# A change to a kernel

A Trainium2 kernel in raw Bass. Each change is traced through the code before it is run; then its result is given, and at the end why.

## The inputs

From the reference program:

~~~python
D_MODEL = 1024
BATCH = 1
SEQ = 1024
DEPTH = 1
DEC_BATCH = 8
DEC_SEQ = 1
PAST_LEN = 8192
PAGE_SIZE = 128
D_ATTN = D_MODEL // 2
D_CONV = D_MODEL // 2
N_HEADS = 8
HEAD_DIM = D_ATTN // N_HEADS
N_KV_HEADS = N_HEADS
N_IDX_HEADS = 8
IDX_DIM = 64
TOPK_MAX = 256
CONV_W = 31
N_BUCKETS = 32
MAX_DISTANCE = 128
Q_BLOCK = 128
EPS = 1e-6
D_IN_PROJ = 2 * D_ATTN + 2 * N_KV_HEADS * HEAD_DIM + N_IDX_HEADS * IDX_DIM + IDX_DIM + N_IDX_HEADS + 3 * D_CONV
kernel_name = "hymba_dsa_conformer_decode_step"
_drawn_inputs = setup_inputs
def setup_inputs(seed: int = 0) -> dict:
    key = jax.random.key(seed)
    ks = jax.random.split(key, 20)
    n_pages = PAST_LEN // PAGE_SIZE
    n_phys = (DEC_BATCH * n_pages * 5) // 4
    nrm = jax.random.normal
    f32 = jnp.float32
    x_prompt = nrm(ks[0], (BATCH, SEQ, D_MODEL), f32)
    x_sample = nrm(ks[1], (DEC_BATCH, DEC_SEQ, D_MODEL), f32)
    cache_k = nrm(ks[2], (DEPTH, n_phys, PAGE_SIZE, N_KV_HEADS, HEAD_DIM), f32)
    cache_v = nrm(ks[3], (DEPTH, n_phys, PAGE_SIZE, N_KV_HEADS, HEAD_DIM), f32)
    cache_k_idx = nrm(ks[4], (DEPTH, n_phys, PAGE_SIZE, IDX_DIM), f32)
    state_conv = 0.5 * nrm(ks[5], (DEPTH, DEC_BATCH, CONV_W - 1, D_CONV), f32)
    page_table = jax.random.permutation(ks[6], n_phys)[:DEC_BATCH * n_pages].reshape(DEC_BATCH, n_pages).astype(jnp.int32)
    rel_bias = 0.5 * nrm(ks[7], (N_BUCKETS, N_HEADS), f32)
    norm_g = 1.0 + 0.05 * nrm(ks[8], (DEPTH, D_MODEL), f32)
    w_in = nrm(ks[9], (DEPTH, D_MODEL, D_IN_PROJ), f32) * (D_MODEL ** -0.5)
    q_norm_g = 1.0 + 0.05 * nrm(ks[10], (DEPTH, HEAD_DIM), f32)
    k_norm_g = 1.0 + 0.05 * nrm(ks[11], (DEPTH, HEAD_DIM), f32)
    dw_w = nrm(ks[12], (DEPTH, CONV_W, D_CONV), f32) * (CONV_W ** -0.5)
    dw_b = 0.02 * nrm(ks[13], (DEPTH, D_CONV), f32)
    ln_g = 1.0 + 0.05 * nrm(ks[14], (DEPTH, D_CONV), f32)
    ln_b = 0.02 * nrm(ks[15], (DEPTH, D_CONV), f32)
    w_out = nrm(ks[16], (DEPTH, D_ATTN + D_CONV, D_MODEL), f32) * ((D_ATTN + D_CONV) ** -0.5)
    return {'x_prompt': x_prompt, 'x_sample': x_sample, 'cache_k': cache_k, 'cache_v': cache_v,
            'cache_k_idx': cache_k_idx, 'state_conv': state_conv, 'page_table': page_table,
            'rel_bias': rel_bias, 'norm_g': norm_g, 'w_in': w_in, 'q_norm_g': q_norm_g,
            'k_norm_g': k_norm_g, 'dw_w': dw_w, 'dw_b': dw_b, 'ln_g': ln_g, 'ln_b': ln_b,
            'w_out': w_out}
def setup_inputs(seed=0):
    import zlib
    import numpy as np
    out = dict(_drawn_inputs(seed))
    spreads = {}
    factors = {'rel_bias': 3.054, 'q_norm_g': 8.0, 'dw_b': 5.588, 'ln_g': 3.714, 'ln_b': 8.0}
    for name, (base, spread) in spreads.items():
        noise = np.random.default_rng([zlib.crc32(name.encode()), seed]).standard_normal(out[name].shape)
        drawn = base * np.exp(spread * noise) if base else spread * noise
        out[name] = jnp.asarray(drawn.astype(out[name].dtype))
    for name, factor in factors.items():
        out[name] = (out[name] * factor).astype(out[name].dtype)
    return out
~~~

## The kernel

This version passes the check below. Parts that the changes do not touch are left out, as marked.

~~~python
import concourse.bass as bass
from concourse import mybir
F32 = mybir.dt.float32
BF16 = mybir.dt.bfloat16
U16 = mybir.dt.uint16
U32 = mybir.dt.uint32
I32 = mybir.dt.int32
ALU = mybir.AluOpType
ACT = mybir.ActivationFunctionType
AXX = mybir.AxisListType.X
P = 128
D = 1024
KC = D // P
SEQ = 1024
NT = SEQ // P
NB = 8
ROWS = SEQ + NB
H = 8
HD = 64
DA = H * HD
TOPK = 256
PAST = 8192
PAGE = 128
# ... lines 24 to 26 left out
CW = 31
# ... lines 28 to 30 left out
EPS = 1e-6
BAND = 2 * P
# ... lines 33 to 39 stand in the diff
    import numpy as np
    n = np.arange(0, PAST + 1)
# ... lines 42 to 91 left out
class PsumPlan:
    def __init__(self, nc, units):
        self.units = units
        self.fs = {u: nc.alloc_semaphore(f"psum_full_{u}") for u in units}
        self.ds = {u: nc.alloc_semaphore(f"psum_drained_{u}") for u in units}
# ... lines 97 to 99 left out
        before = [(self.ds[u], self.n[u]) for u in self.units if self.n[u] and self.units[u] & self.units[unit]]
# ... lines 101 to 103 left out
    def full(self, tag):
        u, n = self.at[tag]
        return self.fs[u], n
    def drained(self, tag):
        u, n = self.at[tag]
        return self.ds[u], n
    def fill_sem(self, tag):
        return self.fs[self.at[tag][0]]
    def drain_sem(self, tag):
        return self.ds[self.at[tag][0]]
def build(nc, offs, x_prompt, x_sample, cache_k, cache_v, cache_ki, state_conv, page_table, rel_bias, norm_g,
# ... lines 115 to 117 left out
    scd = nc.dram_tensor("decode_scores", [NB * PAST], F32, kind="Internal").ap()
    tpd = nc.dram_tensor("bias_rows", [H, P * FW], F32, kind="Internal").ap()
# ... lines 120 to 129 left out
    def sb(name, shape, dt, off=None):
        return nc.alloc_sbuf_tensor_at(name, shape, dt, offset=region(nbytes(shape, dt)) if off is None else off)
# ... lines 132 to 134 left out
    rV = region(NT * 512 * 4)
    rQI = region(4 * SEQ * 4)
    rGC = region(4 * SEQ * 4)
# ... lines 138 to 140 left out
    rTP = region(H * BAND * 4)
    rKV = region(8256)
# ... lines 143 to 147 left out
    sgj = sb("sgj", [P, 4, SEQ], BF16, rQK)
    qT = sb("qT", [P, 4, SEQ], F32, rQK)
    meq = sb("meq", [P, SEQ], BF16, rQK + 13408)
    lnsq = sb("lnsq", [P, 4, SEQ], F32, rQK)[:, :, 0:512]
# ... lines 152 to 158 stand in the diff
    drelu = sb("drelu", [P, 2, 512], F32, rGC + 8192)
    Qb = sb("Qb", [P, 4, 2, 4, 8], F32, rGC + 12288)
    Wb = sb("Wb", [P, 4, 4, 4], F32, rGC + 13312)
# ... lines 162 to 168 stand in the diff
    stN = sb("stN", [120, 2, 512], F32, rGC + 8192)
# ... lines 170 to 176 stand in the diff
    oneh = sb("oneh", [NBK, FW], F32, rSC)
    selnew = sb("selnew", [NB, P], F32, rSC + 1536)
    SC = sb("SC", [P, 4480], F32, rSC)
    kiT = sb("kiT", [P, SEQ], F32, rKI)
# ... lines 181 to 188 stand in the diff
    srow = sb("srow", [NB, 512], F32, rKV + 6176)
    KVr = sb("KVr", [P, 3, 512], F32, rKV)
# ... lines 191 to 207 left out
    def sk(name, shape, dt):
        o = kat[0]
        kat[0] += (nbytes(shape, dt) + 31) // 32 * 32
# ... lines 211 to 217 stand in the diff
    mcum = sb("mcum", [P, SEQ], U16, rQZ)
    rSD = region((SEG + 1) * 4)
# ... lines 220 to 226 left out
    ident = const("ident")
# ... lines 228 to 236 left out
    wI = sb("wI", [P, NT, 8], F32)
    sT = sb("sT", [P, 4, 4, NB], F32)
    sx = sb("sx", [P, 4, NB], F32)
# ... lines 240 to 259 left out
    dsc = sb("dsc", [P, 8], F32)
    ix = sk("ix", [P, 8, 16], F32)
# ... lines 262 to 277 left out
    def sc(i):
        a = sum((j + 1) * P for j in range(2, i))
        return SC[:, a:a + (i + 1) * P]
    ps = nc.alloc_psum_tensor("ps", [P, 8, 512], F32)
# ... lines 282 to 284 left out
    plan = PsumPlan(nc, units)
    bank = {u: min(b) for u, b in units.items()}
    def pt(tag):
        return ps[:, bank[plan.at[tag][0]], :]
    def pair_of(tag, n):
        b = bank[plan.at[tag][0]]
        return ps[:, b:b + 2, :].rearrange("p b n -> p (b n)")[:, 0:n]
    sem = nc.alloc_semaphore
# ... lines 293 to 309 left out
    ul_out = sem("ul_out")
    tp_out = sem("tp_out")
    tp_in = sem("tp_in")
# ... lines 313 to 316 left out
    ct_used = sem("ct_used")
    cleared = sem("cleared")
    qb_ready = sem("qb_ready")
    wb_ready = sem("wb_ready")
    snew_ready = sem("snew_ready")
# ... lines 322 to 328 stand in the diff
    cand_ready = sem("cand_ready")
    act_counted = sem("act_counted")
# ... lines 331 to 346 stand in the diff
    exp_done = sem("exp_done")
    pv_done = sem("pv_done")
# ... lines 349 to 359 left out
    THIRD = ROWS // 3
    PIECES = 12
    QI_PIECES = [2, 5, 8, 11, 0, 1, 3, 4, 6, 7, 9, 10]
    def piece_rows(m):
        a = m % 3 * THIRD
# ... lines 365 to 371 stand in the diff
    DVE_BLOCKS = (5, 3)
    NA = len(ACT_BLOCKS)
    DVE_CHUNKS = [0, 1, 2, 3]
    NTAP = len(DVE_CHUNKS) * CW
    K_FROM = 2
    AT = {"state": 16, "conv": 19, "mean": 21, "squares": 22, "variance": 25, "spread": 25, "silu": 26, "gate": 28,
          "own_flag": 28, "own_logit": 32, "logits": 33, "rows": 34, "exp": 36, "probs": 37, "columns": 38, "own_prob": 39,
          "own_value": 40, "mix": 57}
    V_AT = [42, 46, 50, 54]
    Y = [(t, half) for t in list(range(NT - 1, 0, -1)) + [NT, 0] for half in range(2)]
# ... lines 382 to 391 stand in the diff
    block.__enter__()
    @block.tensor
    def _(pe):
        seen = {}
        def wait(s, v):
            if seen.get(s.name, 0) < v:
                seen[s.name] = v
                pe.wait_ge(s, v)
        def begin(tag, unit):
            for s, v in plan.take(tag, unit):
                wait(s, v)
            return pt(tag)
        def mm(out, lhsT, rhs, start=True, stop=True):
            return nc.tensor.matmul(out, lhsT, rhs, start=start, stop=stop)
        def tr(out, in_, n=P):
            return nc.tensor.transpose(out, in_, ident[0:n, 0:n])
        wait(const_in, 16)
        for t in range(NT):
            wait(x_normed, t + 1)
            for half in range(2):
# ... lines 412 to 414 left out
                last.then_inc(plan.fill_sem(("xt", t, half)), 1)
# ... lines 416 to 419 left out
        last.then_inc(plan.fill_sem(("xt", NT, 0)), 1)
# ... lines 421 to 424 left out
        last.then_inc(plan.fill_sem("chw"), 1)
        ring = [0]
        def natural(g, t):
# ... lines 428 to 433 left out
            o = begin(("z", g, t), f"b{ring[0] % 4}")
            ring[0] += 1
# ... lines 436 to 446 stand in the diff
            last.then_inc(plan.fill_sem(("zt", g, m)), 1)
        def back_to_rows(g):
            for m in range(2, PIECES, 3):
                wait(*plan.drained(("zt", g, m)))
            o = begin(("z", g, NT), f"b{ring[0] % 4}")
            ring[0] += 1
            for c in range(4):
                last = tr(o[0:NB, c * P:(c + 1) * P], sx[:, c, :])
            last.then_inc(plan.fill_sem(("z", g, NT)), 1)
        def ki_transpose(t):
            wait(*plan.drained(("z", "kw", t)))
            o = begin(("kt", t), f"b{4 + t % 2}")
            tr(o[:, 0:P], kiN[:, t, :, :].rearrange("p a d -> p (a d)")).then_inc(plan.fill_sem(("kt", t)), 1)
        for t in range(NT + 1):
            natural("kw", t)
# ... lines 462 to 464 left out
        wait(small_in, 16 * 6)
# ... lines 466 to 481 stand in the diff
            for pb in range(4):
                for db in range(2):
                    for h in range(H):
                        a = (db * 8 + h) * 4
                        last = mm(o[32 * pb:32 * pb + 32, a:a + 4], srow[:, h * HD + db * 32:h * HD + db * 32 + 32],
                                  const("selpb", NB)[:, pb * 4:pb * 4 + 4])
            last.then_inc(plan.fill_sem("Qb"), 1)
            wait(wb_ready, 1)
            o = begin("Wb", "b5")
            mm(o[:, 0:16], wrep[:].rearrange("b a h -> b (a h)"), const("selpb", NB)).then_inc(plan.fill_sem("Wb"), 1)
        def own_score():
# ... lines 493 to 514 stand in the diff
            o = begin(("dw", n), "b7")
# ... lines 516 to 522 stand in the diff
                src = ct[:, ch % 4].rearrange("p (j d c) -> p d j c", d=2, c=32)
# ... lines 524 to 549 stand in the diff
            transposed("ga", m)
        for m in range(PIECES):
            transposed("gc", m)
        def equal_before():
            wait(made["equals_counted"], 1)
            o = begin("eqoff", "b6")
            mm(o[:, 0:1], const("strict"), dC[:, SEG:SEG + 1]).then_inc(plan.fill_sem("eqoff"), 1)
        def chosen_before():
            wait(made["chosen_counted"], 1)
            o = begin("off", "b7")
            mm(o[:, 0:1], const("strict"), dC[:, SEG:SEG + 1]).then_inc(plan.fill_sem("off"), 1)
        def rank_row(s):
            wait(made["rank_selectors"], 1)
# ... lines 563 to 565 left out
            mm(o[:, :], OH[r:r + 32, b % 2, tl * P:(tl + 1) * P], dM[r:r + 32, 0:SEG]).then_inc(plan.fill_sem(("gr", s)), 1)
        def rank_pages(q):
# ... lines 568 to 572 left out
            last.then_inc(plan.fill_sem(("pages", q)), 1)
        def norm_transpose(n):
# ... lines 575 to 581 left out
            last.then_inc(plan.fill_sem(("tr", g, t)), 1)
# ... lines 583 to 632 left out
        def scores(p):
# ... lines 634 to 638 left out
            L = (i + 1) * P
# ... lines 640 to 655 left out
            last.then_inc(plan.fill_sem(("pt", n, grp)), 1)
# ... lines 657 to 787 left out
    def _(act):
        def copy(out, in_, tag, scale=1.0, func=ACT.Copy):
            act.wait_ge(*plan.full(tag))
            nc.scalar.activation(out, in_, func, scale=scale).then_inc(plan.drain_sem(tag), 1)
# ... lines 792 to 795 left out
        for t in range(NT + 1):
            act.wait_ge(x_in[t], 16)
            src = xn[:, t, :] if t < NT else xs[:, :]
# ... lines 799 to 810 left out
        for t in range(NT + 1):
            tag = ("z", "kw", t)
            act.wait_ge(*plan.full(tag))
            if t < NT:
                nc.scalar.activation(kiN[:, t], pt(tag)[:, 0:HD].unsqueeze(1).broadcast_to([P, 2, HD]), ACT.Copy)
                nc.scalar.activation(wI[:, t, :], pt(tag)[:, HD:HD + 8], ACT.Copy, scale=8 ** -0.5).then_inc(plan.drain_sem(tag), 1)
            else:
                nc.scalar.activation(kiS[:, :], pt(tag)[0:NB, 0:HD], ACT.Copy)
                nc.scalar.activation(wS[:, :], pt(tag)[0:NB, HD:HD + 8], ACT.Copy, scale=8 ** -0.5).then_inc(plan.drain_sem(tag), 1)
# ... lines 820 to 823 left out
        def sample_row(g, func):
            j = ROW_GROUPS.index(g)
            if j == 1:
                act.wait_ge(snew_ready, 1)
            tag = ("z", g, NT)
            act.wait_ge(*plan.full(tag))
            nc.scalar.activation(srow[:, :], pt(tag)[0:NB, :], func).then_inc(plan.drain_sem(tag), 1)
            act.wait_ge(*plan.drained(tag))
            nc.scalar.activation(ss[0:NB, 15:16], ss[0:NB, 14:15], ACT.Copy).then_inc(srow_done, 1)
        def piece_out(g, m, dst, sdst, func):
            a, n = piece_rows(m)
            tag = ("zt", g, m)
            if n < THIRD:
# ... lines 837 to 860 stand in the diff
                act.wait_ge(scd_out[n // 2 % 2], 64 * (n // 4))
            nc.scalar.activation(sc16[n // 2 % 2][:, :, n % 2, :], pt(("dw", n))[0:16, :].rearrange("p (j c) -> p c j", c=32),
# ... lines 863 to 868 stand in the diff
            act.wait_ge(drelu_done, n + 1)
            nc.scalar.activation(ss[0:NB, 15:16], ss[0:NB, 14:15], ACT.Copy).then_inc(plan.drain_sem(("ds", n)), 1)
            if n >= 1:
# ... lines 872 to 906 stand in the diff
                else:
                    copy(V[:, m, :], pt(("z", g, m)), ("z", g, m))
            if g == "ga":
                a, n = piece_rows(m)
                piece_out(g, m, gaT[:, m // 3, a:a + n], sT[:, 2], ACT.Silu)
            if g == "gc":
# ... lines 913 to 918 stand in the diff
                s = sc(i)
# ... lines 920 to 928 left out
        def norm_out(n):
            g, t = NORMED[n]
            if t < NT:
                dst = kT if g == "k" else qT
                if n == NT + 1:
                    act.wait_ge(made["key_bias"], 1)
# ... lines 935 to 937 left out
                copy(dst[:, :, t * P:(t + 1) * P], pt(("tr", g, t)).rearrange("p (c n) -> p c n", c=4), ("tr", g, t),
                     scale=1.0 if g == "k" else -HD ** -0.5)
# ... lines 940 to 968 left out
        def exps(n):
            i, h = STEPS[n]
            L = (i + 1) * P
# ... lines 972 to 1007 left out
    def _(v):
        steps = [0]
        vec = nc.vector
# ... lines 1011 to 1036 left out
        for ch in range(8):
# ... lines 1038 to 1042 left out
        v.wait_ge(*plan.drained(("z", "kw", NT)))
        vec.tensor_copy(wrep[:], wS[:, :].unsqueeze(1).broadcast_to([NB, 16, 8])).then_inc(wb_ready, 1)
# ... lines 1045 to 1052 stand in the diff
            for m in range(lo, hi):
                c, j = DVE_CHUNKS[m // CW], m % CW
                if m == 0:
                    v.wait_ge(uzero_done, 1)
# ... lines 1057 to 1063 stand in the diff
                    ins = vec.tensor_scalar(acc_, src, chw[:, c, 0:1], chw[:, c, CW:CW + 1], ALU.mult, ALU.add)
# ... lines 1065 to 1081 stand in the diff
            src = pt("Qb")[r, 0:64].rearrange("p (d h a) -> p a d h", d=2, h=8)
            last = vec.tensor_copy(Qb[r, :, :, pb, :], src)
            if pb == 3:
                last.then_inc(plan.drain_sem("Qb"), 1)
# ... lines 1086 to 1088 left out
        vec.memset(dsc[:, 3:4], 0.0).then_inc(qb_ready, 1)
        v.wait_ge(*plan.full("Wb"))
        vec.tensor_tensor(Wb[:].rearrange("p a b c -> p b a c"), pt("Wb")[:, 0:16].rearrange("p (b a) -> p b a", b=4).unsqueeze(3).broadcast_to([P, 4, 4, 4]),
# ... lines 1092 to 1098 stand in the diff
        link(vec.tensor_tensor(sn[:, 0:8], sn[:, 0:8], wS[:, :], ALU.mult))
# ... lines 1100 to 1121 stand in the diff
            v.wait_ge(causal_done, i - 1)
        def count(op, against, first):
# ... lines 1124 to 1173 left out
        def mask(j):
            s = rows[j]
            L = s.shape[1]
# ... lines 1177 to 1186 left out
        vec.tensor_tensor_scan(dC[:], dE[:], dE[:], 0.0, ALU.add, ALU.max).then_inc(made["equals_counted"], 1)
# ... lines 1188 to 1193 left out
            vec.tensor_tensor_scan(dC[:], dM[:], dM[:], 0.0, ALU.add, ALU.max).then_inc(made["chosen_counted"], 1)
# ... lines 1195 to 1231 left out
            vec.tensor_copy(idx[:], acc).then_inc(made["cache_rows"], 1)
# ... lines 1233 to 1235 left out
            vec.tensor_copy(isn8[:], isnew[:, 8:16].unsqueeze(2).broadcast_to([P, 8, 8])).then_inc(made["own_key_flags"], 1)
# ... lines 1237 to 1239 left out
        def key_bias(h):
# ... lines 1241 to 1246 left out
        def norm(n):
# ... lines 1248 to 1256 left out
            if n >= 2:
                g2, t2 = NORMED[n - 2]
                if t2 < NT:
                    v.wait_ge(*plan.full(("tr", g2, t2)))
                if g2 == "k":
                    v.wait_ge(zn_out[n % 2], zn_stored(n - 2))
            vec.tensor_tensor(o, z, nrs[0:r, :].unsqueeze(2).broadcast_to([r, H, HD]), ALU.mult).then_inc(plan.drain_sem(("z", g, t)), 1)
            v.wait_ge(*plan.drained(("z", g, t)))
            gain = gqB[0:r, 0 if g == "k" else 1, :].unsqueeze(1).broadcast_to([r, H, HD])
            dst = zq[:, :].rearrange("p (h d) -> p h d", h=H) if (g, t) == ("q", NT) else o
            vec.tensor_tensor(dst, o, gain, ALU.mult).then_inc(zn_ready, 1)
        def center(n, tag, c_ap, w):
            v.wait_ge(*plan.full(("mn", tag)))
            m = pt(("mn", tag))[:, 0:w].unsqueeze(1).broadcast_to([P, 4, w])
            vec.tensor_tensor(c_ap, c_ap, m, ALU.subtract).then_inc(plan.drain_sem(("mn", tag)), 1)
            v.wait_ge(*plan.drained(("mn", tag)))
            vec.memset(dsc[:, 5:6], 0.0).then_inc(lnc, 1)
        def spread(tag, c_ap, w, r, t):
# ... lines 1275 to 1278 left out
            vec.tensor_tensor(c_ap, c_ap, r.unsqueeze(1).broadcast_to([P, 4, w]), ALU.mult).then_inc(plan.drain_sem(("vr", tag)), 1)
            v.wait_ge(*plan.drained(("vr", tag)))
            vec.memset(dsc[:, 6:7], 0.0).then_inc(lnn, 1)
        def gate(n, c_ap, g_ap, out):
            v.wait_ge(lna, n + 1)
# ... lines 1284 to 1291 stand in the diff
                chosen()
            if n == 1:
# ... lines 1294 to 1308 left out
            if n == 14:
                for half in range(2):
                    tag = ("vc", half)
                    v.wait_ge(*plan.full(tag))
                    vec.tensor_scalar(ss[:, 4 * half:4 * half + 4], pt(tag)[:, 0:4], EPS, None, ALU.add).then_inc(plan.drain_sem(tag), 1)
                    v.wait_ge(*plan.drained(tag))
                rsqrt(rst[:, 0:8], ss[:, 0:8], rtm[:, 0:8])
                vec.memset(dsc[:, 4:5], 0.0).then_inc(made["row_scales"], 1)
        def decode_piece(n):
            if n == 11:
# ... lines 1319 to 1324 left out
                vec.scalar_tensor_tensor(pn8[:, 0:8], pn8[:, 0:8], HD ** -0.5, rb0[:, :], ALU.mult, ALU.add).then_inc(made["own_logit"], 1)
# ... lines 1326 to 1438 left out
        def minimum(n):
            i, h = STEPS[n]
            L = (i + 1) * P
# ... lines 1442 to 1453 left out
            vec.tensor_tensor_reduce(out=Pm[:, n % 3, 0:L], in0=s, in1=m, scale=1.0, scalar=3.0e38, op0=ALU.add, op1=ALU.min,
                                     accum_out=mn[:, n % 4:n % 4 + 1]).then_inc(plan.drain_sem(("S", n)), 1)
# ... lines 1456 to 1471 left out
        for u in range(sum(1 for a in Y_ADD if a < len(STEPS)), len(Y)):
            residual(u)
# ... lines 1474 to 1480 stand in the diff
        def load_cached(n):
            for ch in range(4 * n, 4 * n + 4):
                if n == 0:
                    for t in range(NT):
                        for half in range(2):
                            g.wait_ge(*plan.full(("xt", t, half)))
                else:
                    g.wait_ge(ct_ready, ch - 3)
                pool.indirect_dma_start(out=cin[:, ch % 4, :], out_offset=None, in_=pages_ap,
                                        in_offset=bass.IndirectOffsetOnAxis(ap=pidx[:, ch % 8, ch // 8:ch // 8 + 1], axis=0),
                                        bounds_check=NPHYS * 8 - 1, oob_is_err=False).then_inc(cin_in[ch % 4], 16)
# ... lines 1492 to 1516 stand in the diff
        def fetch(src, col, dst, done):
            pool.indirect_dma_start(out=dst, out_offset=None, in_=src.rearrange("a n k h d -> (a n k) (h d)"),
                                    in_offset=bass.IndirectOffsetOnAxis(ap=idx[:, col:col + 1], axis=0),
                                    bounds_check=NPHYS * PAGE - 1, oob_is_err=False).then_inc(done, 16)
        g.wait_ge(made["cache_rows"], 1)
        for k in range(2):
            g.wait_ge(zn_out[k], zn_stored(16 + k))
            g.wait_ge(*plan.full(("tr", "q", k)))
# ... lines 1525 to 1541 left out
    def _(sp):
        nstore = [0]
        def keep(dst, src):
            sp.dma_start(dst, src).then_inc(store, 16)
# ... lines 1546 to 1550 left out
        sp.dma_start(gqB[:, 0, :], kg[0:1, :].broadcast_to([P, HD])).then_inc(small_in, 16)
        sp.dma_start(gqB[:, 1, :], qg[0:1, :].broadcast_to([P, HD])).then_inc(small_in, 16)
        sp.dma_start(oneh[:, :], consts[0:NBK, offs["onehot"][0]:offs["onehot"][0] + FW]).then_inc(small_in, 16)
# ... lines 1554 to 1558 left out
        for j, src in enumerate((dw_w[0], dw_b, ln_g, ln_b)):
            dst = rows34[0:CW, :] if j == 0 else rows34[CW + j - 1:CW + j, :]
            sp.dma_start(dst, src).then_inc(chan_in, 16)
        def load_w(gi):
            g = ORDER[gi]
            a, n = COLS[g]
            if gi >= 2:
                before = ORDER[gi - 2]
                sp.wait_ge(*plan.full(("zt", before, QI_PIECES[-1] if before == "qi" else PIECES - 1) if before in TRANSPOSED else ("z", before, NT)))
            sp.dma_start(W[:, gi % 2, :, 0:n], w_in[0, :, a:a + n].rearrange("(k p) n -> p k n", p=P)).then_inc(w_in_sem[gi % 2], 16)
# ... lines 1569 to 1573 left out
        for t in range(NT + 1):
            sp.wait_ge(*plan.drained(("z", "kw", t)))
        sp.dma_start(ki_p[0, 0].rearrange("(t p) d -> p t d", p=P), kiN[:, :, 0, :]).then_inc(ki_stored, 16)
        sp.dma_start(ki_s[0, :, 0, :], kiS[:, :]).then_inc(ki_stored, 16)
# ... lines 1578 to 1591 stand in the diff
            pair = n // 2
            for pb in range(4):
                row = 2 * pair + pb // 2
                dst = bass.AP(scd.tensor, row * PAST + (pb % 2) * 32 * PAGE, [[16, 4], [64, 64], [1, 16]])
                sp.dma_start(dst, sc16[pair % 2][4 * pb:4 * pb + 4].rearrange("p c f j -> p (c f) j")).then_inc(scd_out[pair % 2], 16)
# ... lines 1597 to 1602 stand in the diff
            keep(v_p[0, 0, t * P:(t + 1) * P].rearrange("t h d -> t (h d)"), V[:, t, :])
        sp.wait_ge(srow_done, 2)
        sp.dma_start(v_s[0, :, 0].rearrange("b h d -> b (h d)"), srow[:, :]).then_inc(srow_out, 16)
        load_w(6)
        load_w(7)
        sp.wait_ge(made["equals_counted"], 1)
# ... lines 1609 to 1611 left out
        for n, (g, t) in enumerate(NORMED):
            if g == "k":
                sp.wait_ge(zn_ready, n + 1)
                src = zN[0:P if t < NT else NB, n % 2, :]
                if t < NT:
                    dst = k_p[0, 0, t * P:(t + 1) * P].rearrange("t h d -> t (h d)")
# ... lines 1618 to 1623 stand in the diff
        sp.wait_ge(zn_out[0], zn_stored(16))
# ... lines 1625 to 1641 left out
        for u, (t, half) in enumerate(Y):
# ... lines 1643 to 1645 left out
            dst = y_p[0, t * P:(t + 1) * P, cs] if t < NT else y_s[:, 0, cs]
            sp.dma_start(dst, resid[u % 2][0:r, :]).then_inc(y_out[u % 2], 16)
# ... lines 1648 to 1676 left out
~~~

## The check

Each version is built for the chip and then run in the instruction-level simulator with its race detector on. The run must end, and the outputs must be finite and agree with the reference within bounds. A version can fail by a data race, a semaphore race, a deadlock, NaN or inf, wrong values, a read of memory that it has not written, or a refusal by the build. The simulator fills memory that was never written with NaN and refuses most reads of bytes that still belong to an earlier tile. The race detector takes semaphore waits and drains, with what follows from them, as order. Queue order serves between TensorE's matmuls and transposes, except in the row-tile case below; on another engine it does not order a compute instruction's write after an earlier compute instruction's read, whatever the distance. It also counts as data races, when nothing orders them, two engines on one PSUM bank and 32-partition quadrant, reads included; two matmuls from different row tiles of one tiling mode into one bank and quadrant; and two Pool instructions in which different Q7 cores both read or both write the same 16 partitions, the cores being counted from each operand's start partition. A wait on an engine's compute instruction covers its earlier compute instructions. Most reads of SBUF or PSUM bytes last written under another tensor's name are refused, padding included.

## Change 1, to the kernel above

~~~diff
--- before.py
+++ after.py
@@ -33,7 +33,7 @@
 FW = 3 * P
 COLS = {"q": (0, 512), "k": (512, 512), "v": (1024, 512), "ga": (1536, 512), "qi": (2048, 512),
         "kw": (2560, 72), "glua": (2632, 512), "glub": (3144, 512), "gc": (3656, 512)}
-ORDER = ["kw", "glub", "glua", "qi", "v", "ga", "gc", "k", "q"]
+ORDER = ["kw", "qi", "glub", "glua", "v", "ga", "gc", "k", "q"]
 TRANSPOSED = {"qi", "glub", "glua", "ga", "gc"}
 def bucket_edges():
     import math
@@ -152,7 +152,6 @@
     kT = sb("kT", [P, 4, SEQ], F32, rQK + 16384)
     V = sb("V", [P, NT, 512], F32, rV)
     qiT = sb("qiT", [P, 4, SEQ], F32, rQI)
-    glua_r = sb("glua_r", [P, 2, 512], F32, rV + 12288)
     gaT = sb("gaT", [P, 4, SEQ], F32, rQI)
     gB = sb("gB", [P, D], F32, rGC)
     kiN = sb("kiN", [P, NT, 2, HD], F32, rGC + 4096)
@@ -162,7 +161,7 @@
     wrep = sb("wrep", [NB, 16, 8], F32, rGC + 13568)
     rows34 = sb("rows34", [CW + 3, 512], F32, rGC + 14080)
     kiS = sb("kiS", [NB, HD], F32, rGC + 16128)
-    ctmp = sb("ctmp", [P, 2, SEQ], F32, rGC)
+    ctmp = sb("ctmp", [P, 2, SEQ], F32, rTP)
     gcT = sb("gcT", [P, 4, SEQ], F32, rGC)
     zsr = sb("zsr", [NB, 4, 512], F32, rGC)
     mk = sb("mk", [P, 2, 512], F32, rGC + 8192)
@@ -170,7 +169,7 @@
     stT = sb("stT", [P, 4, 240], F32, rGC + 12288)
     tprow = sb("tprow", [H, FW], F32, rV)
     sqj = sb("sqj", [P, D], F32, rV + 12288)
-    relu = sb("relu", [P, 2, 1024], F32, rV)
+    relu = sb("relu", [P, 4, 512], F32, rV)
     sc16 = [sb("sc16a", [16, 32, 2, 16], F32, rKV), sb("sc16b", [16, 32, 2, 16], F32, rV + 8192)]
     uT = sb("uT", [P, 4, CW - 1 + SEQ], F32, rU)
     conv = uT[:, :, CW - 1:CW - 1 + SEQ]
@@ -181,8 +180,7 @@
     TP = sb("TP", [P, H, BAND], F32, rTP)
     zN = sb("zN", [P, 2, 512], F32, rKV)
     nsq = sb("nsq", [P, 512], F32, rKV + 4096)
-    ulast = sb("ulast", [CW - 1, 512], F32, rKV)
-    unew = sb("unew", [NB, 512], F32, rKV + 4096)
+    ulast = sb("ulast", [CW - 1, 512], F32, rKV + 4096)
     xs = sb("xs", [NB, D], F32, rKV)
     eqm = sb("eqm", [P, SEQ], BF16, rKV)
     junk = sb("junk", [P, SEQ], BF16, rKV + 4096)
@@ -211,7 +209,7 @@
         assert kat[0] <= rKI + SEQ * 4
         return sb(name, shape, dt, o)
     rQZ = region(4 * P * 4)
-    qz = sb("qz", [P, 2, 2, P], F32, rQZ)
+    unew = sb("unew", [NB, 512], F32, rQZ)
     resid = [sb("resid0", [P, 512], F32, rQZ), sb("resid1", [P, 512], F32, rKV + 6144)]
     vrow = sb("vrow", [P, 512], F32, rSC + 12800)
     vslot = [KVr[:, 0, :], KVr[:, 1, :], KVr[:, 2, :], vrow[:, :]]
@@ -322,7 +320,6 @@
     drelu_done = sem("drelu_done")
     scd_out = [sem(f"scd_out{i}") for i in range(2)]
     sd_in = sem("sd_in")
-    qz_ready = sem("qz_ready")
     relu_used = sem("relu_used")
     causal_done = sem("causal_done")
     masks_done = sem("masks_done")
@@ -331,16 +328,14 @@
     pool_step = sem("pool_step")
     ki_stored = sem("ki_stored")
     uzero_done = sem("uzero_done")
-    last_rows_read = sem("last_rows_read")
     un_out = sem("un_out")
-    u_done = sem("u_done")
     taps_done = sem("taps_done")
     chain_s = sem("dve_chain")
     zs_in = sem("zs_in")
     vv_in = [sem(f"vv_in{i}") for i in range(4)]
     st_in = sem("st_in")
     made = {n: sem(n) for n in (
-        "equals_counted", "chosen_counted", "rank_selectors", "cache_rows", "own_key_flags", "key_bias", "decode_u", "decode_conv", "own_logit",
+        "equals_counted", "chosen_counted", "rank_selectors", "cache_rows", "own_key_flags", "key_bias", "decode_u_rows", "decode_u", "decode_conv", "own_logit",
         "logits", "logit_max", "logits_exp", "probs", "probs_cleared", "own_value", "row_masked", "row_scales", "keys_used")}
     kv_in = [sem(f"kv_in{i}") for i in range(3)]
     v_used = sem("v_used")
@@ -365,7 +360,17 @@
         return a, min(THIRD, SEQ - a)
     RANKED = [(b, tl) for tl in range(2) for par in range(2) for b in range(par, NB, 2)]
     STEPS = [(i, h) for i in range(NT - 1, -1, -1) for h in range(H)]
-    INDEX_STEPS = [(i, h) for i in range(2, NT) for h in range(H)]
+    CHUNKS = [(i, hp, a) for i in range(2, NT) for hp in range(H // 2) for a in range(0, (i + 1) * P, 512)]
+    def width(n):
+        i, hp, a = CHUNKS[n]
+        return min(512, (i + 1) * P - a)
+    GLU = [(g, m) for c in range(4) for g in ("glub", "glua") for m in range(3 * c, 3 * c + 3)]
+    CACHED_SLOT = [2 * n - 3 for n in range(8)]
+    def chunks_in(s):
+        return range(s * len(CHUNKS) // len(GLU), (s + 1) * len(CHUNKS) // len(GLU))
+    TAPS_IN = [0] * 6 + [1] * 6 + [3] * 12
+    TAPS_EARLY = 80
+    EVACUATED_EARLY = 7
     DURING_SEARCH = [("v", m) for m in range(9)] + [("ga", m) for m in range(PIECES)] + [("gc", m) for m in range(PIECES)]
     BITS = 31
     ACT_BLOCKS = (7, 6, 4, 2)
@@ -382,10 +387,8 @@
     YEARLY = 8
     Y_FROM, Y_RATE = 34, 2
     Y_ADD = [Y_FROM + (8 * u + 7) // Y_RATE + 1 for u in range(YEARLY)]
-    def cached_before(n):
-        return min(8, (n + 1) // 5)
     def evacuated_after(r):
-        return min(len(DURING_SEARCH), (r + 1) * 33 // 32)
+        return min(len(DURING_SEARCH), EVACUATED_EARLY + r + 1)
     def zn_stored(n):
         return 16 * sum(1 for j in range(n % 2, n + 1, 2) if NORMED[j][0] == "k")
     block = nc.Block()
@@ -436,11 +439,11 @@
             for k in range(KC):
                 last = mm(o[0:rows, 0:n], xT[:, k, t * P:t * P + rows], W[:, gi % 2, k, 0:n], k == 0, k == KC - 1)
             last.then_inc(plan.fill_sem(("z", g, t)), 1)
-        def transposed(g, m):
+        def transposed(g, m, banks=4):
             gi = ORDER.index(g)
             wait(w_in_sem[gi % 2], 16 * (gi // 2 + 1))
             c, a = m // 3, m % 3 * THIRD
-            o = begin(("zt", g, m), f"b{ring[0] % 4}")
+            o = begin(("zt", g, m), f"b{ring[0] % banks}")
             ring[0] += 1
             for k in range(KC):
                 last = mm(o[:, 0:THIRD], W[:, gi % 2, k, c * P:(c + 1) * P], xT[:, k, a:a + THIRD], k == 0, k == KC - 1)
@@ -466,16 +469,10 @@
         o = begin("tp", "b4")
         mm(o[0:H, 0:FW], rb[0:NBK, 0:H], oneh[:, :]).then_inc(plan.fill_sem("tp"), 1)
         def last_rows(c):
-            wait(u_done, 3 * c + 3)
-            o = begin("cp", "b6") if c == 0 else pt("cp")
-            last = tr(o[0:CW - 1, c * P:(c + 1) * P], uT[:, c, SEQ:SEQ + CW - 1])
-            last.then_inc(plan.fill_sem("cp") if c == 3 else last_rows_read, 1)
-        for c in range(4):
-            for g in ("glub", "glua"):
-                for m in range(3 * c, 3 * c + 3):
-                    transposed(g, m)
-            if c >= 1:
-                last_rows(c - 1)
+            for m in range(3 * c, 3 * c + 3):
+                wait(*plan.drained(("zt", "glua", m)))
+            o = begin(("cp", c), "b7")
+            tr(o[0:CW - 1, 0:P], uT[:, c, SEQ:SEQ + CW - 1]).then_inc(plan.fill_sem(("cp", c)), 1)
         def index_operands():
             wait(srow_done, 1)
             o = begin("Qb", "b4")
@@ -493,22 +490,6 @@
             wait(snew_ready, 1)
             o = begin("sn", "b6")
             mm(o[:, 0:1], selnew[:, :], sn[:, 8:9]).then_inc(plan.fill_sem("sn"), 1)
-        for j, m in enumerate(QI_PIECES):
-            transposed("qi", m)
-            if j == 1:
-                last_rows(3)
-            if j == 4:
-                back_to_rows("qi")
-            if j == 5:
-                wait(made["decode_u"], 1)
-                o = begin("urow", "b7")
-                for c in range(4):
-                    last = tr(o[0:NB, c * P:(c + 1) * P], sT[:, 1, c, :])
-                last.then_inc(plan.fill_sem("urow"), 1)
-            if j == 6:
-                index_operands()
-            if j == 9:
-                own_score()
         def weigh(n):
             wait(drelu_done, n + 1)
             wait(*plan.drained("Wb"))
@@ -516,7 +497,7 @@
             mm(o[0:16, :], Wb[:, n // 2].rearrange("p a b -> p (a b)"), drelu[:, n % 2, :]).then_inc(plan.fill_sem(("dw", n)), 1)
         def cached(n):
             wait(qb_ready, 1)
-            o = begin(("ds", n), f"b{4 + n % 2}")
+            o = begin(("ds", n), "b6")
             for g in range(4):
                 ch = n * 4 + g
                 wait(ct_ready, ch + 1)
@@ -524,26 +505,46 @@
                 for db in range(2):
                     last = mm(o[32 * g:32 * g + 32, :], Qb[:, n // 2, db].rearrange("p a h -> p (a h)"), src[:, db],
                               db == 0, db == 1)
-                last.then_inc(ct_used, 1)
-            nc.tensor.matmul(ps[0:1, 6, 0:1], ident[0:1, 0:1], ident[0:1, 0:1], start=True, stop=True) \
-                .then_inc(plan.fill_sem(("ds", n)), 1)
+                last.then_inc(ct_used if g < 3 else plan.fill_sem(("ds", n)), 1)
             if n >= 1:
                 weigh(n - 1)
             if n == 7:
                 weigh(7)
-        done = 0
-        for n, (i, h) in enumerate(INDEX_STEPS):
-            wait(qz_ready, n + 1)
-            begin(("ix", i, h), ("SA", "SB")[n % 2])
-            L = (i + 1) * P
-            o = pair_of(("ix", i, h), L)
-            for a in range(0, L, 512):
-                b = min(a + 512, L)
-                last = mm(o[:, a:b], qz[:, h % 2, n // 2 % 2, :], kiT[:, a:b])
-            last.then_inc(plan.fill_sem(("ix", i, h)), 1)
-            while done < cached_before(n):
-                cached(done)
-                done += 1
+        def index_scores(n):
+            i, hp, a = CHUNKS[n]
+            for m in range(PIECES):
+                wait(*plan.drained(("zt", "qi", m)))
+            for t in range(i + 1):
+                wait(*plan.drained(("kt", t)))
+            for e in range(2):
+                begin(("ix", n, e), f"b{2 + 2 * (n % 2) + e}")
+            for e in range(2):
+                r = slice(64 * e, 64 * e + 64)
+                mm(pt(("ix", n, e))[:, 0:width(n)], qiT[r, hp, i * P:(i + 1) * P], kiT[r, a:a + width(n)]).then_inc(plan.fill_sem(("ix", n, e)), 1)
+        for j, m in enumerate(QI_PIECES):
+            transposed("qi", m)
+            if j == 4:
+                back_to_rows("qi")
+            if j == 6:
+                index_operands()
+            if j == 9:
+                own_score()
+            if j >= 10:
+                cached(j - 10)
+        for s, (g, m) in enumerate(GLU):
+            transposed(g, m, 2)
+            for n in chunks_in(s):
+                index_scores(n)
+            if s in CACHED_SLOT:
+                cached(CACHED_SLOT.index(s))
+            if s % 6 == 1 and s > 6:
+                last_rows(s // 6 - 1)
+        last_rows(3)
+        wait(made["decode_u"], 1)
+        o = begin("urow", "b7")
+        for c in range(4):
+            last = tr(o[0:NB, c * P:(c + 1) * P], sT[:, 1, c, :])
+        last.then_inc(plan.fill_sem("urow"), 1)
         for t in range(NT + 1):
             natural("v", t)
         for m in range(PIECES):
@@ -837,24 +838,6 @@
                 act.wait_ge(*plan.full(tag))
                 nc.scalar.activation(sdst[:, m // 3, :], pt(tag)[:, n:THIRD], func)
             copy(dst, pt(tag)[:, 0:n], tag, func=func)
-        for c in range(4):
-            for m in range(3 * c, 3 * c + 3):
-                a, n = piece_rows(m)
-                piece_out("glub", m, uT[:, c, CW - 1 + a:CW - 1 + a + n], sT[:, 0], ACT.Sigmoid)
-            for m in range(3 * c, 3 * c + 3):
-                a, n = piece_rows(m)
-                if m >= 2:
-                    act.wait_ge(u_done, m - 1)
-                piece_out("glua", m, glua_r[:, m % 2, 0:n], sT[:, 1], ACT.Copy)
-        for j, m in enumerate(QI_PIECES):
-            a, n = piece_rows(m)
-            if j == 2:
-                copy(ulast[:, :], pt("cp")[0:CW - 1, :], "cp")
-            if j == 5:
-                sample_row("qi", ACT.Copy)
-            if j == 6:
-                copy(unew[:, :], pt("urow")[0:NB, :], "urow")
-            piece_out("qi", m, qiT[:, m // 3, a:a + n], sx, ACT.Copy)
         def scores_out(n):
             act.wait_ge(*plan.full(("dw", n)))
             if n >= 4:
@@ -863,6 +846,7 @@
                                  ACT.Copy).then_inc(plan.drain_sem(("dw", n)), 1)
         def cached_out(n):
             act.wait_ge(*plan.full(("ds", n)))
+            act.wait_ge(ct_used, 3 * (n + 1))
             if n >= 2:
                 act.wait_ge(*plan.full(("dw", n - 2)))
             nc.scalar.activation(drelu[:, n % 2, :], pt(("ds", n)), ACT.Relu, scale=HD ** -0.5).then_inc(drelu_done, 1)
@@ -872,35 +856,40 @@
                 scores_out(n - 1)
             if n == 7:
                 scores_out(7)
-        def index_query(n):
-            i, h = INDEX_STEPS[n]
-            r = 64 * (h % 2)
-            if n >= 4:
-                act.wait_ge(*plan.full(("ix",) + INDEX_STEPS[n - 4]))
-            nc.scalar.activation(qz[r:r + 64, h % 2, n // 2 % 2, :], qiT[r:r + 64, h // 2, i * P:(i + 1) * P], ACT.Copy).then_inc(qz_ready, 1)
-        done = 0
-        act.wait_ge(pool_step, 1)
-        for m in QI_PIECES[-4:]:
-            act.wait_ge(*plan.drained(("zt", "qi", m)))
-        for n in range(4):
-            index_query(n)
+        for j, m in enumerate(QI_PIECES):
+            a, n = piece_rows(m)
+            if j == 5:
+                sample_row("qi", ACT.Copy)
+            piece_out("qi", m, qiT[:, m // 3, a:a + n], sx, ACT.Copy)
+            if j >= 10:
+                cached_out(j - 10)
+        def index_relu(n):
+            for e in range(2):
+                tag = ("ix", n, e)
+                u = 2 * n + e
+                act.wait_ge(*plan.full(tag))
+                if u >= 4:
+                    act.wait_ge(relu_used, u - 3)
+                nc.scalar.activation(relu[:, u % 4, 0:width(n)], pt(tag)[:, 0:width(n)], ACT.Relu, scale=HD ** -0.5).then_inc(plan.drain_sem(tag), 1)
+        def last_rows_out(c):
+            copy(ulast[:, c * P:(c + 1) * P], pt(("cp", c))[0:CW - 1, 0:P], ("cp", c))
         act.wait_ge(tp_out, 16)
-        for n, (i, h) in enumerate(INDEX_STEPS):
-            tag = ("ix", i, h)
-            L = (i + 1) * P
-            act.wait_ge(*plan.full(tag))
-            if n >= 2:
-                act.wait_ge(relu_used, n - 1)
-            nc.scalar.activation(relu[:, n % 2, 0:L], pair_of(tag, L), ACT.Relu, scale=HD ** -0.5).then_inc(plan.drain_sem(tag), 1)
-            if n + 4 < len(INDEX_STEPS):
-                index_query(n + 4)
-            while done < cached_before(n):
-                cached_out(done)
-                done += 1
+        for s, (g, m) in enumerate(GLU):
+            a, n = piece_rows(m)
+            if g == "glub":
+                piece_out("glub", m, uT[:, m // 3, CW - 1 + a:CW - 1 + a + n], sT[:, 0], ACT.Sigmoid)
+            for n in chunks_in(s):
+                index_relu(n)
+            if s in CACHED_SLOT:
+                cached_out(CACHED_SLOT.index(s))
+            if s % 6 == 1 and s > 6:
+                last_rows_out(s // 6 - 1)
+        last_rows_out(3)
+        copy(unew[:, :], pt("urow")[0:NB, :], "urow")
         def evacuate(g, m):
             if g == "v":
                 if m == 0:
-                    act.wait_ge(relu_used, len(INDEX_STEPS))
+                    act.wait_ge(relu_used, 2 * len(CHUNKS))
                     act.wait_ge(scd_out[1], 128)
                 if m == NT:
                     sample_row(g, ACT.Copy)
@@ -913,6 +902,9 @@
                 a, n = piece_rows(m)
                 piece_out(g, m, gcT[:, m // 3, a:a + n], sT[:, 3], ACT.Silu)
         ev = 0
+        while ev < EVACUATED_EARLY:
+            evacuate(*DURING_SEARCH[ev])
+            ev += 1
         for r in range(BITS + 1):
             act.wait_ge(cand_ready, r + 1)
             for j, i in enumerate(ACT_BLOCKS):
@@ -1045,8 +1037,10 @@
         def cached_turn(n):
             for ch in range(4 * n, 4 * n + 4):
                 v.wait_ge(cin_in[ch % 4], 16 * (ch // 4 + 1))
-                if ch >= 4:
-                    v.wait_ge(ct_used, ch - 3)
+                if ch >= 4 and ch % 4 < 3:
+                    v.wait_ge(ct_used, 3 * (n - 1) + ch % 4 + 1)
+                elif ch >= 4:
+                    v.wait_ge(*plan.full(("ds", n - 1)))
                 vec.transpose(ct[:, ch % 4, :], cin[:, ch % 4, :]).then_inc(ct_ready, 1)
         cached_turn(0)
         def taps(lo, hi):
@@ -1057,7 +1051,8 @@
                     v.wait_ge(*plan.drained("chw"))
                     v.wait_ge(ki_stored, 32)
                 if j == 0:
-                    v.wait_ge(u_done, 3 * c + 3)
+                    for k in range(3 * c, 3 * c + 3):
+                        v.wait_ge(*plan.drained(("zt", "glua", k)))
                 src = uT[:, c, j:j + SEQ]
                 acc_ = ctmp[:, m // CW % 2, :]
                 if j == 0:
@@ -1065,17 +1060,9 @@
                 else:
                     v.wait_ge(taps_done, m)
                     if j == CW - 1:
-                        if c < 3:
-                            v.wait_ge(last_rows_read, c + 1)
-                        else:
-                            v.wait_ge(*plan.full("cp"))
+                        v.wait_ge(*plan.full(("cp", c)))
                     ins = vec.scalar_tensor_tensor(conv[:, c, :] if j == CW - 1 else acc_, src, chw[:, c, j:j + 1], acc_, ALU.mult, ALU.add)
                 ins.then_inc(taps_done, 1)
-        taps(0, CW + 24)
-        for g in ("glub", "glua"):
-            v.wait_ge(*plan.drained(("zt", g, PIECES - 1)))
-        vec.tensor_tensor(sT[:, 1], sT[:, 1], sT[:, 0], ALU.mult).then_inc(made["decode_u"], 1)
-        taps(CW + 24, NTAP - 12)
         v.wait_ge(*plan.full("Qb"))
         for pb in range(4):
             r = slice(32 * pb, 32 * pb + 32)
@@ -1092,7 +1079,6 @@
                           const("maskw").rearrange("p (b c) -> p b c", b=4).unsqueeze(2).broadcast_to([P, 4, 4, 4]), ALU.mult).then_inc(plan.drain_sem("Wb"), 1)
         v.wait_ge(srow_done, 1)
         tmp = zN[0:NB, 0, :].rearrange("p (h d) -> p h d", h=H)
-        v.wait_ge(ul_out, 16)
         link(vec.tensor_tensor(tmp, srow[:, :].rearrange("p (h d) -> p h d", h=H), kiS[:, :].unsqueeze(1).broadcast_to([NB, H, HD]), ALU.mult))
         link(vec.reduce_sum(sn[:, 0:8], tmp, AXX))
         link(vec.tensor_scalar(sn[:, 0:8], sn[:, 0:8], 0.0, HD ** -0.5, ALU.max, ALU.mult))
@@ -1100,22 +1086,42 @@
         vec.reduce_sum(sn[:, 8:9], sn[:, 0:8], AXX).then_inc(snew_ready, 1)
         v.wait_ge(*plan.full("sn"))
         vec.tensor_tensor(SD[:, SEG:SEG + 1], pt("sn")[:, 0:1], const("negcol"), ALU.add).then_inc(plan.drain_sem("sn"), 1)
-        taps(NTAP - 12, NTAP)
-        done = 0
-        for n, (i, h) in enumerate(INDEX_STEPS):
-            L = (i + 1) * P
-            v.wait_ge(*plan.drained(("ix", i, h)))
-            if h == 0:
-                vec.tensor_scalar(sc(i), relu[:, n % 2, 0:L], wI[:, i, h:h + 1], None, ALU.mult).then_inc(relu_used, 1)
-            else:
-                v.wait_ge(relu_used, n)
-                vec.scalar_tensor_tensor(sc(i), relu[:, n % 2, 0:L], wI[:, i, h:h + 1], sc(i), ALU.mult, ALU.add).then_inc(relu_used, 1)
-            while done < cached_before(n):
-                done += 1
-                if done < 8:
-                    cached_turn(done)
+        cached_turn(1)
+        def gated(m):
+            c = m // 3
+            a, n = piece_rows(m)
+            d = uT[:, c, CW - 1 + a:CW - 1 + a + n]
+            z = pt(("zt", "glua", m))
+            v.wait_ge(*plan.drained(("zt", "glub", m)))
+            v.wait_ge(*plan.full(("zt", "glua", m)))
+            if n < THIRD:
+                vec.tensor_tensor(sT[:, 1, c, :], z[:, n:THIRD], sT[:, 0, c, :], ALU.mult).then_inc(made["decode_u_rows"], 1)
+            vec.tensor_tensor(d, z[:, 0:n], d, ALU.mult).then_inc(plan.drain_sem(("zt", "glua", m)), 1)
+        def weighted(n):
+            i, hp, a = CHUNKS[n]
+            for e in range(2):
+                u, h = 2 * n + e, 2 * hp + e
+                src, dst = relu[:, u % 4, 0:width(n)], sc(i)[:, a:a + width(n)]
+                v.wait_ge(*plan.drained(("ix", n, e)))
+                if h == 0:
+                    vec.tensor_scalar(dst, src, wI[:, i, 0:1], None, ALU.mult).then_inc(relu_used, 1)
+                else:
+                    v.wait_ge(relu_used, u)
+                    vec.scalar_tensor_tensor(dst, src, wI[:, i, h:h + 1], dst, ALU.mult, ALU.add).then_inc(relu_used, 1)
+        for s, (g, m) in enumerate(GLU):
+            if g == "glua":
+                gated(m)
+            for n in chunks_in(s):
+                weighted(n)
+            if s + 1 in CACHED_SLOT:
+                cached_turn(CACHED_SLOT.index(s + 1))
+            taps(sum(TAPS_IN[:s]), sum(TAPS_IN[:s + 1]))
+        v.wait_ge(made["decode_u_rows"], 4)
+        vec.memset(dsc[:, 7:8], 0.0).then_inc(made["decode_u"], 1)
+        taps(sum(TAPS_IN), TAPS_EARLY)
         rows = [sc(i) for i in ACT_BLOCKS + DVE_BLOCKS] + [SD[:, :]]
         v.wait_ge(sd_in, 16)
+        v.wait_ge(ul_out, 16)
         v.wait_ge(un_out, 16)
         link(vec.memset(c32[:].rearrange("p a b -> p (a b)"), 0.0))
         for i in range(2, NT):
@@ -1284,8 +1290,11 @@
             vec.tensor_tensor(out, c_ap, g_ap, ALU.mult).then_inc(mixc_done, 1)
         def half_of(x, n):
             return x[:, :, n * 512:(n + 1) * 512]
+        rest = NTAP - TAPS_EARLY
         for n in range(len(NORMED)):
             norm(n)
+            if n < 9:
+                taps(TAPS_EARLY + n * rest // 9, TAPS_EARLY + (n + 1) * rest // 9)
             if 2 <= n <= 7:
                 mask(n - 2)
             if n == 0:
@@ -1474,7 +1483,6 @@
     @block.gpsimd
     def _(g):
         pool = nc.gpsimd
-        pool.memset(qz[:].rearrange("p a b n -> p (a b n)"), 0.0).then_inc(pool_step, 1)
         pool.memset(uT[:, :, 0:CW - 1], 0.0).then_inc(uzero_done, 1)
         g.wait_ge(pidx_ready, 1)
         pages_ap = cache_ki.rearrange("a n (c k) d -> (a n c) (k d)", c=8)
@@ -1492,25 +1500,15 @@
         def loaded(n):
             for k in range(4):
                 g.wait_ge(cin_in[k], 16 * n)
-        load_cached(0)
-        load_cached(1)
-        loaded(2)
-        for m in range(PIECES):
-            a, n = piece_rows(m)
-            g.wait_ge(*plan.drained(("zt", "glua", m)))
-            g.wait_ge(*plan.drained(("zt", "glub", m)))
-            d = uT[:, m // 3, CW - 1 + a:CW - 1 + a + n]
-            pool.tensor_tensor(d, d, glua_r[:, m % 2, 0:n], ALU.mult).then_inc(u_done, 1)
-        g.wait_ge(u_done, PIECES)
-        for n in range(2, 8):
+        for n in range(8):
             load_cached(n)
         loaded(8)
         pool.memset(cmask, 0.0).then_inc(pool_step, 1)
-        g.wait_ge(pool_step, 2)
+        g.wait_ge(pool_step, 1)
         pool.affine_select(out=cmask[:, P:2 * P], in_=cmask[:, P:2 * P], compare_op=ALU.is_ge, fill=-MASKED, base=0,
                            pattern=[[-1, P]], channel_multiplier=1).then_inc(pool_step, 1)
         for i in range(2, NT):
-            g.wait_ge(relu_used, (i - 1) * H)
+            g.wait_ge(relu_used, 2 * sum(1 for x in CHUNKS if x[0] <= i))
             d = sc(i)[:, i * P:(i + 1) * P]
             pool.affine_select(out=d, in_=d, compare_op=ALU.is_ge, fill=NEG, base=0, pattern=[[-1, P]],
                                channel_multiplier=1).then_inc(causal_done, 1)
@@ -1578,14 +1576,7 @@
         load_w(2)
         sp.wait_ge(*plan.drained("tp"))
         sp.dma_start(tpd.rearrange("h (p x) -> h p x", p=P), tprow[:, :].unsqueeze(1).broadcast_to([H, P, FW])).then_inc(tp_out, 16)
-        sp.wait_ge(tp_out, 16)
-        sp.dma_start(TP[:], bass.AP(tpd.tensor, P - 1, [[FW - 1, P], [P * FW, H], [1, BAND]])).then_inc(tp_in, 16)
         load_w(3)
-        sp.wait_ge(*plan.drained("cp"))
-        sp.dma_start(conv_p[0, 0], ulast[:, :]).then_inc(ul_out, 16)
-        sp.wait_ge(*plan.drained("urow"))
-        sp.dma_start(conv_s[0, :, CW - 2, :], unew[:, :]).then_inc(un_out, 16)
-        load_w(4)
         for n in range(1, 8, 2):
             for q in (n - 1, n):
                 sp.wait_ge(*plan.drained(("dw", q)))
@@ -1597,6 +1588,12 @@
         sp.wait_ge(scd_out[0], 128)
         sp.wait_ge(scd_out[1], 128)
         sp.dma_start(SD[:, 0:SEG], scd.rearrange("(p n) -> p n", n=SEG)).then_inc(sd_in, 16)
+        load_w(4)
+        for c in range(4):
+            sp.wait_ge(*plan.drained(("cp", c)))
+        sp.dma_start(conv_p[0, 0], ulast[:, :]).then_inc(ul_out, 16)
+        sp.wait_ge(*plan.drained("urow"))
+        sp.dma_start(conv_s[0, :, CW - 2, :], unew[:, :]).then_inc(un_out, 16)
         load_w(5)
         for t in range(NT):
             sp.wait_ge(*plan.drained(("z", "v", t)))
@@ -1618,6 +1615,9 @@
                 else:
                     dst = k_s[0, :, 0].rearrange("b h d -> b (h d)")
                 sp.dma_start(dst, src).then_inc(zn_out[n % 2], 16)
+        sp.wait_ge(taps_done, NTAP)
+        sp.wait_ge(tp_out, 16)
+        sp.dma_start(TP[:], bass.AP(tpd.tensor, P - 1, [[FW - 1, P], [P * FW, H], [1, BAND]])).then_inc(tp_in, 16)
         sp.wait_ge(*plan.full(("z", "q", NT)))
         sp.dma_start(W[:].rearrange("p a k n -> p (a k n)").rearrange("p (k n) -> p k n", n=D), w_out[0].rearrange("(k p) n -> p k n", p=P)).then_inc(wout_in, 16)
         keep(conv_s[0, :, 0:CW - 2, :], state_conv[0, :, 1:CW - 1, :])
~~~

### Trace

1. Hunks in order.
- `ORDER` puts qi second. `glua_r` and `qz` go. `ctmp` moves from rGC to rTP. `relu` becomes [P,4,512]. `ulast` moves to rKV+4096 and `unew` to rQZ.
- `qz_ready`, `last_rows_read` and `u_done` go; "decode_u_rows" comes. `CHUNKS`, `GLU`, `CACHED_SLOT`, `TAPS_IN`, `TAPS_EARLY` and the early evacuations are new.
- PE: qi first. GLU pieces use b0/b1, ix uses b2..b5, ds uses b6, and dw, cp and urow use b7.
- ACT follows the same slots. DVE does the GLU product, the chunk sums and the taps, with the late taps spread over norms 0..8.
- Pool loads all cached keys and drops the product; `pool_step` is one lower. SP stores later and loads TP after `taps_done`.

2. Weights. Slots: kw 0, qi 1, glub 0, glua 1, v 0. `load_w(2)` waits for z kw NT. `load_w(3)` has before = "qi" and waits on `QI_PIECES[-1]`. `load_w(4)` waits for glub 11. Counts are 16*(gi//2+1): qi 16, glub 32, glua 32. SP then waits for dw 0..7, whose last, dw(7), comes from `cached(7)` at slot 11. Both GLU weights are already loaded by then, so there is no cycle.

3. Does the qi phase hang? Pieces 2,5,8,11,0 come first; at j=4 `back_to_rows` waits for drains of 2,5,8,11. ACT takes the sample row at its own j=5. At j=6 PE needs `srow_done`; at j=9 it needs `snew_ready`. DVE reaches that after Qb and Wb, both filled at j=6. `cached(0)` needs `qb_ready`. `cached(1)` needs `cached_turn(1)`, which follows the sn read filled at j=9. Everything moves forward.

4. tmp in zN lies on the bytes of sc16a. ACT first writes sc16a after dw(0). That matmul follows `cached(1)`, which waited on `ct_ready` from DVE instructions later than the tmp reads. The write is ordered. ulast now occupies 4096..6144 of rKV, beside sc16a (to 4096) and srow (from 6176), so dropping the old `ul_out` wait before tmp is sound. junk and nsq share its bytes, but `ul_out` is still waited before the search.

5. ct reuse. Three increments per turn: `3 * (n - 1) + ch % 4 + 1` for turn 2, block 0 gives 4, exactly the matmul of turn 1, g=0. Block 3 uses full ds(n-1). The wait on `ct_used` 3*(n+1) in `cached_out` is 3 first and 24 last, matching 8*3. ds drains only after `drelu_done`, and drelu reuse waits on dw(n-2).

6. Row tiles. The e=0 matmul reads partitions 0..63 into b2 or b4, e=1 reads 64..127 into b3 or b5. The Trainium skill's PSUM page forbids two row tiles in one bank and quadrant together; each pair has separate banks, and reuse waits for drains. Widths are at most 512 columns, one bank. kiN holds the key twice, so kiT rows 64..127 hold the same key.

7. Chunks. i=2,3 give 4 each, i=4..7 give 8 each: 40 in total, 80 relu units. Unit 4 waits `relu_used` 1, unit 79 waits 76: the reader of the slot four back is done. h=0 starts each column range; h=1 waits u. For i=4, hp=1, a=0, the wait on u covers the hp=0 sums. Pool waits 8 for i=2, 16 for i=3, 80 for i=7. sc(2) overwrites oneh, but PE's oneh read precedes the ix completion that DVE depends on; selnew likewise.

8. The product. For m=2, n=336, so columns 336..344 form the eight sample rows, and four such increments meet `made["decode_u_rows"], 4`. DVE has one PSUM input and one SBUF input, which is legal. It waits for ACT's glub drain and PE's fill. b0/b1 drains alternate between ACT and DVE, but each new fill waits for the previous drain, so the counts cannot swap. The memset then signals `decode_u` once, and PE reads sT for urow.

9. Taps. Slots 0..5 do none, 6..11 one each, 12..23 three each: 42. Tap 0 at slot 6 follows glua 0..2 (slots 3..5). Tap 30 falls in slot 20 and needs cp 0, issued at slot 7. Tap 31 needs glua 3..5, slots 9..11. Taps 42..79 finish c=1 with cp 1 from slot 13 and begin c=2 at 62. The remaining 44 end at n=8: 80+44=124=NTAP. Each in-chain tap waits `taps_done` m, and ctmp half 0 is rewritten at tap 62 after a wait covering its reader at 30. The zero columns are guarded by `uzero_done`.

10. Do slots interlock? At slot 1 PE wants `cached(2)`; DVE turns it in slot 0 after chunk 0 (`chunks_in(0)` = 0, slot 1 = 1..2). At slot 7 PE does `cached(5)` with dw(4), then cp 0 on b7; ACT drains dw(4), then cp 0. DVE's product drains b0/b1 before its own chunk waits. No cycle.

11. rV. relu takes 8192 bytes, sc16b 8192..12288. ACT waits `tp_out` before relu over tprow. V evacuation starts after `relu_used` 80 and `scd_out[1]` 128. Seven early evacuations are v 0..6, not the sample row. The search then reaches min(33, 39)=33. gcT is written only after `cand_ready`, hence after `ki_stored`.

12. rTP. ctmp is 8192 bytes, equal to the region. The old TP load waited only for `tp_out`, so those bytes had no earlier user that needed a wait. The new load waits `taps_done` 124, so no overwrite.

13. Can the late TP load or late conv hang DVE? TP needs norm(8) and its taps. If `key_bias` reads TP before that, DVE stalls for ever; its call and waits are left out. ACT requires it only at `n == NT + 1`, so a call at n=8 or just after fits. lnsq overlaps meq, which masks use through n=7, so the layer norm plausibly starts after n=7, too. A hidden wait for `pool_step` 3 would also hang; the printed users are consistent, and `causal_done` covers cmask.

14. unew shares rQZ with mcum and resid0; `un_out` is waited before the search. Its producer chain (last_rows(3), decode_u, ACT copy, SP) needs nothing later on DVE.

15. Weighing: no printed line fails. The riskiest new access is ctmp on TP's bytes, closed by `sp.wait_ge(taps_done, NTAP)`. The residual risk is a hang through unseen waits on TP or `pool_step`. The forecast is a pass.

Verdict before the run: it passes the check (chance of passing: 71 in 100).

### Result

The version passed the check. It also gave the right result on a Trainium2 chip.

## Why change 1 passed

A near version read memory that it had not written, or went out of bounds:

~~~text
RuntimeError: Attempt to read data for sbuf tensor ctmp_70 (id: 27) accessed memory that's potentially conflicting with
  - gcT_71 (line 131, 
~~~

From that version to this one:

~~~diff
--- before.py
+++ after.py
@@ -162,5 +162,5 @@
     rows34 = sb("rows34", [CW + 3, 512], F32, rGC + 14080)
     kiS = sb("kiS", [NB, HD], F32, rGC + 16128)
-    ctmp = sb("ctmp", [P, 2, SEQ], F32, rGC)
+    ctmp = sb("ctmp", [P, 2, SEQ], F32, rTP)
     gcT = sb("gcT", [P, 4, SEQ], F32, rGC)
     zsr = sb("zsr", [NB, 4, 512], F32, rGC)
@@ -1294,6 +1294,6 @@
         for n in range(len(NORMED)):
             norm(n)
-            if n < 11:
-                taps(TAPS_EARLY + n * rest // 11, TAPS_EARLY + (n + 1) * rest // 11)
+            if n < 9:
+                taps(TAPS_EARLY + n * rest // 9, TAPS_EARLY + (n + 1) * rest // 9)
             if 2 <= n <= 7:
                 mask(n - 2)
@@ -1577,6 +1577,4 @@
         sp.wait_ge(*plan.drained("tp"))
         sp.dma_start(tpd.rearrange("h (p x) -> h p x", p=P), tprow[:, :].unsqueeze(1).broadcast_to([H, P, FW])).then_inc(tp_out, 16)
-        sp.wait_ge(tp_out, 16)
-        sp.dma_start(TP[:], bass.AP(tpd.tensor, P - 1, [[FW - 1, P], [P * FW, H], [1, BAND]])).then_inc(tp_in, 16)
         load_w(3)
         for n in range(1, 8, 2):
@@ -1618,4 +1616,7 @@
                     dst = k_s[0, :, 0].rearrange("b h d -> b (h d)")
                 sp.dma_start(dst, src).then_inc(zn_out[n % 2], 16)
+        sp.wait_ge(taps_done, NTAP)
+        sp.wait_ge(tp_out, 16)
+        sp.dma_start(TP[:], bass.AP(tpd.tensor, P - 1, [[FW - 1, P], [P * FW, H], [1, BAND]])).then_inc(tp_in, 16)
         sp.wait_ge(*plan.full(("z", "q", NT)))
         sp.dma_start(W[:].rearrange("p a k n -> p (a k n)").rearrange("p (k n) -> p k n", n=D), w_out[0].rearrange("(k p) n -> p k n", p=P)).then_inc(wout_in, 16)
~~~

The change leaves 44 of the 124 taps for the norm loop, after the search. Tap 80, c = 2, reads the running sum that tap 79 left in half 0 of `ctmp`.

During the search ACT runs `evacuate` over `DURING_SEARCH`. By r = 25 all 33 entries are done, so the "gc" pieces have filled `gcT` at `rGC`. In the near version `ctmp` was also at `rGC`. A late tap would take gate values for its partial sum, and the message names that pair: a read of `ctmp` on bytes of `gcT`. The deciding rule is the check's: most reads of bytes last written under another tensor's name are refused, this one included.

Here `ctmp` is at `rTP`, and both tensors there take 8192 bytes. That is safe only because the `TP` load left its early place, behind `tp_out` alone, and now follows `sp.wait_ge(taps_done, NTAP)`. All 124 taps are then complete before the DMA writes. Their issue now ends at n = 8 instead of n = 10. Before the change every tap preceded the index sums, so `rGC` was free of `gcT` while `ctmp` lived.

The trace in hindsight. The forecast was right. Step 12 decided it: equal sizes, and the new load behind `taps_done` 124. Step 9 supplies the count, 80 + 44 = 124. Step 11 checked `gcT` only against `ki_stored` and did not mention that `ctmp` had to leave those bytes, which is the near version's fault. Step 13 rested on left-out lines (`key_bias`) and on a guess about when the layer norm starts; the pass settles that no wait there hangs. Step 12's claim that `rTP` had no earlier user is inferred from the old load's waits, and the pass raises no conflict there.

To carry over. When part of an accumulation is moved later, list every tensor that shares its scratch bytes over the new lifetime. If the scratch moves to another region, check that the new region's next writer waits for the last accumulation step, and that this step does not itself wait for that writer.
